# A change to a kernel

A Trainium2 kernel in raw Bass. Each change is traced through the code before it is run; then its result is given, and at the end why.

## The inputs

From the reference program:

~~~python
D_MODEL = 2048
BATCH = 1
SEQ = 256
DEPTH = 1
PLE_DIM = 256
A_HEADS = 16
A_KV_GROUPS = 4
A_REP = A_HEADS // A_KV_GROUPS
HEAD_DIM = 64
A_WIDTH = A_HEADS * HEAD_DIM
A_KV_WIDTH = A_KV_GROUPS * HEAD_DIM
CMP_LEN = 32
CMP_STRIDE = 16
CMP_RATIO = CMP_LEN // CMP_STRIDE
SEL_BLOCK = 64
SEL_TOP_N = 16
WINDOW = 512
Q_BLOCK = 128
FORCE_BONUS = 1000.0
B_WIDTH = D_MODEL // 2
B_GROUPS = 8
B_GROUP_DIM = B_WIDTH // B_GROUPS
B_CHUNK = 128
N_BRANCHES = 2
NEG = -1e30
EPS = 1e-6
IN_SPLITS = [A_WIDTH,
             6 * A_KV_WIDTH,
             3 * A_HEADS,
             A_WIDTH,
             2 * B_WIDTH,
             B_WIDTH,
             N_BRANCHES * D_MODEL]
IN_WIDTH = int(sum(IN_SPLITS))
SPLIT_IDX = [int(c) for c in np.cumsum(IN_SPLITS)[:-1]]
DEPTH_2 = 2
N_META = 16
GRID_W = 64
EPS_2 = 1e-5
N_EVEN = (DEPTH_2 + 1) // 2
N_ODD = DEPTH_2 // 2
SSD_HEAD_DIM = 64
SSD_WIDTH = D_MODEL
SSD_HEADS = SSD_WIDTH // SSD_HEAD_DIM
SSD_GROUPS = 8
SSD_STATE = 128
def setup_inputs(seed=0):
    out = dict(first_inputs(seed))
    for name, value in second_inputs(seed + 1).items():
        if name != "x":
            out[name + "_2"] = value
    return out
def setup_inputs(seed=0):
    import zlib
    import numpy as np
    out = dict(_drawn_inputs(seed))
    spreads = {}
    factors = {'cmp_pe_k': 8.0,
     'cmp_w1_k': 3.673,
     'cmp_w2_k': 3.627,
     'cmp_pe_v': 5.703,
     'ln_v_g': 7.526,
     'ln_v_b': 8.0,
     'sgu_b': 4.974,
     'e_norm_g_2': 3.155,
     'e_conv_b_2': 3.18,
     'e_ssd_norm_g_2': 4.87,
     'e_dw_b_2': 7.323,
     'e_ln_g_2': 8.0,
     'e_ln_b_2': 8.0,
     'o_norm_g_2': 8.0,
     'o_rpb_2': 8.0,
     'final_norm_g_2': 22.166,
     'e_D_2': 37.911}
    for name, (base, spread) in spreads.items():
        noise = np.random.default_rng([zlib.crc32(name.encode()), seed]).standard_normal(out[name].shape)
        drawn = base * np.exp(spread * noise) if base else spread * noise
        out[name] = __import__('jax').numpy.asarray(drawn.astype(out[name].dtype))
    for name, factor in factors.items():
        out[name] = (out[name] * factor).astype(out[name].dtype)
    return out
~~~

## The kernel

This version passes the check below. Parts that the changes do not touch are left out, as marked.

~~~python
from contextlib import ExitStack
import concourse.bass as bass
from concourse import mybir
F = mybir.dt.float32
R = mybir.dt.float32r
ALU = mybir.AluOpType
ACT = mybir.ActivationFunctionType
AX = mybir.AxisListType
ds = bass.ds
P = 128
D = 2048
DT = D // P
S1 = 256
META = 16
T2 = S1 + META
HD = 64
NEG = -1e30
UNITS = 32
HEADS, GROUPS = 16, 4
CMP_LEN, CMP_STRIDE = 32, 16
NC = S1 // CMP_STRIDE - 1
AW = HEADS * HD
# ... lines 23 to 31 left out
C_GATE = AW + 6 * GROUPS * HD
C_ZA = C_GATE + 3 * HEADS
# ... lines 34 to 50 left out
_STREAMS = [("kvc", 1, 4, 2), ("qa", 1, 4, 2), ("qb", 1, 4, 2), ("kvs", 1, 4, 2), ("gate", 0, 1, 1), ("kvw", 1, 4, 2), ("zuz", 8, 32, 16),
# ... lines 52 to 56 left out
class Stream:
    def __init__(self, name, its, chunks, pairs, c0, p0):
        self.name, self.its, self.chunks, self.pairs, self.c0, self.p0 = name, its, chunks, pairs, c0, p0
        self.end = c0 + chunks
        self.ppi = pairs // its if its else pairs
ST = {}
_c = _p = 0
for _n, _i, _k, _q in _STREAMS:
    ST[_n] = Stream(_n, _i, _k, _q, _c, _p)
# ... lines 66 to 82 left out
_done = {"dve": 0, "pool": 0}
for _c, _n in enumerate(STREAM_OF):
    for _h in range(2):
        _who = LO_OF_CHUNK.get(_c, LO_ENGINE.get(_n, "dve"))
        _done[_who] += 1
        LO.append((_who, _done[_who]))
SSD_COLS = [(0, 0, 0, T2, 528), (0, 1, P, T2, 384), (1, 0, 0, P, 256), (1, 1, 0, 2 * P, 0),
# ... lines 90 to 95 stand in the diff
    def do(self, ins):
        ins.then_inc(self.sem, 1)
        self.n += 1
    def sync(self, back=0):
        self.eng.wait_ge(self.sem, self.n - back)
def build(nc, A, out):
    with ExitStack() as ctx:
# ... lines 103 to 105 left out
        def S(name):
            if name not in sems:
                sems[name] = ctx.enter_context(nc.semaphore(name))
            return sems[name]
# ... lines 110 to 112 left out
        MH = sb("op_hi", [P, DT, T2], R)
        ML = sb("op_lo", [P, DT, T2], R)
# ... lines 115 to 122 left out
        slopes = sb("slopes", [P, HEADS])
        nslopes = sb("nslopes", [P, HEADS])
        gates = sb("gates", [P, 2, 3 * HEADS])
# ... lines 126 to 129 left out
        ps = ctx.enter_context(nc.psum_tensor("ps", [P, 8, 512], F))
        def ar(off, *dims):
            n = 1
            for d in dims:
                n *= d
            assert off + n <= AN, (off, dims)
            v = arena[:, off:off + n]
            if len(dims) == 1:
                return v
            names = "abcd"[:len(dims)]
            kw = {names[i]: dims[i] for i in range(len(dims))}
            return v.rearrange(f"p ({' '.join(names)}) -> p {' '.join(names)}", **kw)
        HID = GROUPS * NC
        SQX = ar(16724, 2, 4, T2)
        xnat = ar(14336, 2, D)
        hnat = ar(0, 2, D)
        NGR = ar(18432, P)
        GC = ar(18560, DT)
        DG = ar(18640, 2, P)
        PR = ar(11392, D)
        qkvT = ar(0, 20, S1)
# ... lines 151 to 157 stand in the diff
        W1 = [ar(6144, LP, HD), ar(10240, LP, HD)]
        W2 = [ar(5120, P), ar(5248, HD)]
        peT = ar(5376, 2, 2, LP)
        KB = [ar(18900, LP, GROUPS, NC), ar(7680, LP, GROUPS, NC)]
        GT = ar(7168, S1)
        VCB = [ar(12928, 512), ar(9216, 512)]
        Pc = ar(15424, 2, HEADS, NC)
        PcT = ar(10880, 2, 2, P)
        BC = ar(16416, 2, HEADS, NC)
        MC = ar(16896, 2, HEADS, NC)
# ... lines 168 to 187 left out
        GA = ar(2048, 16, S1)
        GB = ar(9216, 16, S1)
# ... lines 190 to 199 left out
        PH, PL = MH[:, 6:8, 0:S1], ML[:, 6:8, 0:S1]
# ... lines 201 to 242 left out
        def both(b, step, lo, n, o=slice(0, P)):
# ... lines 244 to 267 left out
        SRC = {"kvc": (W_in, AW, 0), "qa": (W_in, 0, 0), "qb": (W_in, AW // 2, 0),
               "kvs": (W_in, AW + 512, 0), "kvw": (W_in, AW + 1024, 0), "zuz": (W_in, C_ZA, 0),
# ... lines 270 to 276 left out
        hi8 = [r[:, :].rearrange("p (t n) -> p t n", t=8) for r in whi]
# ... lines 278 to 281 left out
        acc_free = S("acc_free")
# ... lines 283 to 299 left out
        def load_chunk(sp_eng, s, i, dst, src):
# ... lines 301 to 303 left out
            sp_eng.dma_start(dst, src).then_inc(landed[c % RING], 16)
        def load_stream(sp_eng, name, between=None):
            s = ST[name]
            w, col, row = SRC[name]
            per = s.chunks // s.pairs
            for i in range(s.chunks):
# ... lines 310 to 314 left out
        def split_hi(act, c, n):
# ... lines 316 to 322 left out
            nc.scalar.activation(half_view(whi[c % 2], c, n), half_view(raw[c % RING], c, n), ACT.Copy).then_inc(hi_ready, 1)
        def split_lo(eng, kind, c, n):
            if c >= CHUNKS or LO[2 * c + n][0] != kind:
                return
            own = nc.vector if kind == "dve" else nc.gpsimd
            eng.wait_ge(hi_ready, 2 * c + n + 1)
            own.tensor_tensor(half_view(wlo[c % 2], c, n), half_view(raw[c % RING], c, n), half_view(whi[c % 2], c, n).bitcast(F),
                              ALU.subtract).then_inc(lo_sem[kind], 1)
        def halves(eng, kind, c):
            for n in range(2):
                if kind == "act":
                    split_hi(eng, c, n)
                else:
                    split_lo(eng, kind, c, n)
        def pair_wait(eng, s, j):
            eng.wait_ge(half_done, 2 * (s.c0 + (j + 1) * s.chunks // s.pairs))
        def stream_side(eng, kind, name, evac=None, extra=None, pre=None):
            s = ST[name]
            per = s.chunks // s.pairs
            for i in range(s.chunks):
                if pre is not None:
                    pre(i)
                halves(eng, kind, s.c0 + i + 2)
# ... lines 346 to 348 left out
                    evac(j, (s.p0 + j) % 2)
                if extra is not None:
                    extra(i)
        def multiply(pe, s, i, n, NT, off=0, tile0=0, need=None):
            cpp = s.chunks // s.pairs
            c = s.c0 + i
            j = i // cpp
# ... lines 356 to 362 stand in the diff
                    per = 8 * cpp // groups
                    if (t - tile0) % per == 0:
                        pe.wait_ge(sem, g0 + (t - tile0) // per + 1)
            pe.wait_ge(hi_ready, 2 * c + n + 1)
# ... lines 367 to 382 stand in the diff
            for i in range(lo, s.chunks if hi is None else hi):
                for n in range(2):
                    multiply(pe, s, i, n, NT, off, tile0, need)
        def narrow(pe, name, n, NT):
            s = ST[name]
            c = s.c0
            pe.wait_ge(acc_free, s.p0 - 1)
# ... lines 390 to 394 left out
            for t in range(DT):
                xh, xl = MH[:, t, 0:NT], ML[:, t, 0:NT]
# ... lines 397 to 400 left out
        def pairof(par):
            return slice(2 * par, 2 * par + 2)
        def split_op_act(act, name, src, hi, per, free_at=0, only=None):
# ... lines 404 to 406 left out
            for g in range(n) if only is None else [only]:
                act.wait_ge(src_ready, g0 + g + 1)
                nc.scalar.activation(hi(g), src(g), ACT.Copy).then_inc(mh_ready, 1)
# ... lines 410 to 415 left out
        def op(t, NT, n=4, tile0=0, off=0):
            return lambda g: t[:, tile0 + n * g:tile0 + n * (g + 1), off:off + NT]
# ... lines 418 to 420 left out
        def hi_scaled(act, name, src, row, g, free_at):
# ... lines 422 to 424 left out
            for t in range(4 * g, 4 * g + 4):
                x = src(t)
                ins = nc.scalar.activation(MH[:, t, 0:x.shape[-1]], x, ACT.Copy, scale=PC[:, t, row:row + 1])
            ins.then_inc(mh_ready, 1)
        def lo_scaled(dve, name, src, row, g):
            g0, _ = SPL[name]
            dve.wait_ge(mh_ready, g0 + g + 1)
            for t in range(4 * g, 4 * g + 4):
                x = src(t)
                NT = x.shape[-1]
                ins = nc.vector.scalar_tensor_tensor(out=ML[:, t, 0:NT], in0=x, scalar=PC[:, t, row:row + 1],
                                                     in1=MH[:, t, 0:NT].bitcast(F), op0=ALU.mult, op1=ALU.subtract)
# ... lines 437 to 453 left out
        def _(sp_eng):
# ... lines 455 to 474 left out
            for n in ("qa", "qb", "kvs"):
# ... lines 476 to 479 left out
            for n in ("kvw", "zuz", "merge"):
# ... lines 481 to 510 left out
            load_stream(sp_eng, "z2", between=lambda i: rows_after(ST["zb2"].chunks + i))
            for n in ("oa", "ob", "v"):
                load_stream(sp_eng, n)
            def load_bias(H):
                sp_eng.wait_ge(S("bias_used"), max(0, 2 * (H // 2) - 4) + SEED)
                for t in range(4):
                    src = bass.AP(bias_dram.tensor, (t * 16 * SH + H) * 7 * 32 + (KH - 1) * 32,
                                  [[SH * 7 * 32, 16], [-32, KH], [1, P]])
                    o = HD * (t % 2)
                    nc.sync.dma_start(BIAS[H // 2 % 3][o:o + HD, t // 2, H % 2, :], src).then_inc(S(f"bias_landed_{H // 2 % 3}"), 16)
# ... lines 521 to 526 left out
            for i in range(s.chunks):
# ... lines 528 to 530 left out
            load_stream(sp_eng, "z3", between=lambda i: bias_after(s.chunks + i))
# ... lines 532 to 543 left out
        def _(pool):
# ... lines 545 to 547 left out
            def one(name, chunks=1):
                for i in range(chunks):
                    halves(pool, "pool", ST[name].c0 + i + 2)
# ... lines 551 to 565 left out
            def load_w1(j):
                nm = "kv"[j]
                landed = S(f"w1_landed_{nm}")
                for half in range(2):
                    o = slice(HD * half, HD * (half + 1))
                    nc.gpsimd.dma_start(W1[j][o], A[f"cmp_w1_{nm}"][0].rearrange("(l b) d e -> b d l e", b=2)[half]).then_inc(landed, 16)
# ... lines 572 to 574 left out
                for half in range(2 - j):
                    nc.gpsimd.dma_start(W2[j][0:HD, HD * half:HD * (half + 1)], A[f"cmp_w2_{nm}"][0]).then_inc(landed, 16)
# ... lines 577 to 589 left out
            g.do(nc.gpsimd.affine_select(out=MC, in_=MC, compare_op=ALU.is_ge, fill=0.0, base=-(CMP_LEN - 1),
                                         pattern=[[P, 2], [0, HEADS], [-CMP_STRIDE, NC]], channel_multiplier=1))
# ... lines 592 to 598 left out
            g.do(nc.gpsimd.tensor_tensor(
                BC, dcb.unsqueeze(2).to_broadcast([P, 2, HEADS, NC]),
                nslopes[:, :].unsqueeze(1).unsqueeze(3).to_broadcast([P, 2, HEADS, NC]), ALU.mult))
            g.sync()
            g.do(nc.gpsimd.affine_select(out=BC, in_=BC, compare_op=ALU.is_ge, fill=NEG, base=-(CMP_LEN - 1),
                                         pattern=[[P, 2], [0, HEADS], [-CMP_STRIDE, NC]], channel_multiplier=1))
# ... lines 605 to 607 left out
            for half in range(2):
                g.do(nc.gpsimd.memset(VCB[half], 0.0))
            g.sync()
            pool.wait_ge(S("vcn_ready"), 1)
            for h in range(HEADS):
                r = NC * (h % 8)
                nc.gpsimd.dma_start(VCB[h // 8][r:r + NC, (h % 8) * HD:(h % 8 + 1) * HD],
                                    VCN[0:NC, (h // 4) * HD:(h // 4 + 1) * HD]).then_inc(S("vcb_landed"), 16)
            side("qb")
# ... lines 617 to 619 left out
            for half in range(2):
                src = bass.AP(A["e_D_2"].tensor, half, [[0, HD], [2, DT]])
                nc.gpsimd.dma_start(Dcol[HD * half:HD * (half + 1), :], src, allow_slow_non_contiguous=True).then_inc(S("d_landed"), 16)
            for n in ("zuz", "merge"):
# ... lines 624 to 643 left out
            for i in range(ST["z2"].chunks):
                halves(pool, "pool", ST["z2"].c0 + i + 2)
# ... lines 646 to 651 left out
            for t in range(4):
                for half in range(2):
                    n = SH * 7 // 2
                    src = bass.AP(tab_dram.tensor, half * n * P + GRID - 1 + WIN0[t] - 16 * t, [[P, n], [-1, 16], [1, 32]])
                    nc.gpsimd.dma_start(bias_dram[t, :, half * n:half * n + n, :].rearrange("c h n -> h c n"), src).then_inc(S("bias_stored"), 16)
# ... lines 657 to 674 left out
            for t in range(4):
                for r in range(KH):
                    o = HD * (t % 2)
                    nc.gpsimd.dma_start(MQ[o + r:o + HD:KH, t // 2, :], MW[16 * t:16 * t + 16, WIN0[t]:WIN0[t] + 32]).then_inc(S("mask_spread"), 16)
# ... lines 679 to 688 left out
        def _(act):
# ... lines 690 to 692 left out
            def one(name, chunks=1):
                for i in range(chunks):
                    halves(act, "act", ST[name].c0 + i + 2)
            def tiles(dst, j):
                return dst[:, 2 * j:2 * j + 2, :]
            def copy_to(dst, fn, NT, scale=1.0):
                def evac(j, par):
                    nc.scalar.activation(tiles(dst, j), ps[:, pairof(par), 0:NT], fn,
                                         scale=scale).then_inc(acc_free, 1)
                return evac
            def via_tmp(fn, name, NT):
                def evac(j, par):
                    if TMPC[name] + j >= 2:
                        act.wait_ge(S("tmp_used"), TMPC[name] + j - 1)
                    nc.scalar.activation(TMP[:, par, :, 0:NT], ps[:, pairof(par), 0:NT], fn).then_inc(acc_free, 1)
# ... lines 708 to 717 left out
            def silu_hidden(j):
                act.wait_ge(S("hid_summed"), j + 1)
                nc.scalar.activation(hid[j][0:HD], ps[0:HD, 4, HID * j:HID * j + HID].rearrange("p (g n) -> p g n", g=GROUPS),
                                     ACT.Silu).then_inc(S("hid_act"), 1)
            for g_ in range(4):
                act.wait_ge(src_ready, g_ + 1)
                nc.scalar.activation(op(MH, S1)(g_), h1_psum(g_), ACT.Copy).then_inc(mh_ready, 1)
# ... lines 725 to 729 left out
            side("kvc", copy_to(qkvT[:, 8:12], ACT.Copy, S1))
            side("qa", copy_to(qkvT[:, 0:4], ACT.Copy, S1, scale=HD ** -0.5))
            side("qb", copy_to(qkvT[:, 4:8], ACT.Copy, S1, scale=HD ** -0.5),
                 extra=lambda i: silu_hidden(0) if i == 0 else None)
            silu_hidden(1)
            side("kvs", copy_to(qkvT[:, 12:16], ACT.Copy, S1))
            one("gate")
            act.wait_ge(half_done, 2 * ST["gate"].end)
            g_ = GT[0:3 * HEADS, :]
            nc.scalar.activation(g_, ps[0:3 * HEADS, 2 * (ST["gate"].p0 % 2), 0:S1], ACT.Sigmoid).then_inc(acc_free, 1)
            act.wait_ge(S("cmp_shifted"), 1)
            nc.scalar.activation(Pc, Pc, ACT.Exp).then_inc(S("cmp_exp"), 1)
            def kvw_extra(i):
                if i == 2:
                    act.wait_ge(S("pct_psum"), 1)
                    nc.scalar.activation(PcT[0:120], ps[0:120, 6, :].rearrange("p (a b n) -> p a b n", a=2, b=2),
                                         ACT.Copy).then_inc(S("pct_ready"), 1)
            side("kvw", copy_to(qkvT[:, 16:20], ACT.Copy, S1), extra=kvw_extra)
            zu = ST["zuz"]
            def zuz_to(j):
# ... lines 750 to 756 stand in the diff
                for h in range(2):
# ... lines 758 to 777 stand in the diff
                .then_inc(S("sgu_landed"), 16)
            act.wait_ge(acc_free, ST["merge"].p0)
            mg = ST["merge"]
            for m in range(mg.chunks):
                if m == 31:
                    split_op_act(act, "p", lambda gg: pT, lambda gg: PH, 1, mg.end - 1)
                    for j in range(3):
                        split_op_act(act, "oa1", op(ZA, S1, 2), op(MH, S1, 2), 4, mg.end - 1, only=j)
                if m == 0:
                    split_hi(act, mg.c0 + 2, 1)
                elif m < 31:
                    halves(act, "act", mg.c0 + m + 2)
                if m % 2 == 1:
                    j = m // 2
                    pair_wait(act, mg, j)
                    dst = GA[:, 2 * j:2 * j + 2] if j < 8 else GB[:, 2 * j - 16:2 * j - 14]
                    nc.scalar.activation(dst, ps[:, pairof((mg.p0 + j) % 2), 0:S1],
                                         ACT.Copy if j < 8 else ACT.Sigmoid).then_inc(acc_free, 1)
# ... lines 796 to 812 left out
                if m == 12:
                    for i in range(4):
                        act.wait_ge(S("vn_psum"), i + 1)
                        nc.scalar.activation(VN[:, i // 2, 4 * (i % 2):4 * (i % 2) + 4, :],
                                             ps[:, 4 + i, :].rearrange("p (a n) -> p a n", a=4), ACT.Copy).then_inc(S("vn_ready"), 1)
                if m == 17:
                    act.wait_ge(acc_free, mg.p0 + 8)
                    nc.scalar.activation(GA, GA, ACT.Sigmoid).then_inc(S("ga_sig"), 1)
            s = ST["ple"]
            for i in range(2):
                for j in range(4 * i, 4 * i + 4):
# ... lines 824 to 827 left out
                    nc.scalar.activation(PLEb[:, 2 * j:2 * j + 2, :], ps[:, pairof((s.p0 + j) % 2), 0:S1], ACT.Copy).then_inc(acc_free, 1)
                    if j < 2:
                        split_hi(act, s.c0 + 1, j)
                if i == 1:
                    split_op_act(act, "oa1", op(ZA, S1, 2), op(MH, S1, 2), 4, s.end, only=3)
                halves(act, "act", s.c0 + i + 2)
            def ob1_hi(i):
                if i < 4:
                    split_op_act(act, "ob1", op(ZB, S1, 2), op(MH, S1, 2, 8), 4, ST["ple"].end, only=i)
            side("upa", extra=ob1_hi)
            def merged_early(i):
                if i in (2, 4):
                    split_op_act(act, "merged", op(GA, S1), op(MH, S1), 4, ST["upa"].end, only=i // 2 - 1)
            side("upb", extra=merged_early)
            for gq in range(2, 4):
                split_op_act(act, "merged", op(GA, S1), op(MH, S1), 4, ST["upb"].end, only=gq)
            def x1_early(i):
                if i == 15:
                    for gq in range(2):
                        split_op_act(act, "x1", op(RES, S1, off=META), op(MH, S1), 4, ST["out1"].end - 1, only=gq)
            side("out1", pre=x1_early)
            for gq in range(2, 4):
                split_op_act(act, "x1", op(RES, S1, off=META), op(MH, S1), 4, ST["out1"].end, only=gq)
            def pgate(j, par):
                nc.scalar.activation(tiles(G2, j), ps[:, pairof(par), 0:S1], ACT.Sigmoid).then_inc(acc_free, 1)
            def x2_squares(j):
# ... lines 854 to 856 left out
                slot = 0 if j == 0 else 1 + j % 2
                nc.scalar.activation(SQP[:, slot, 0], RES[:, 2 * j:2 * j + 2, META:T2], ACT.Square)
                for k in range(2):
                    t = 2 * j + k
                    ins = nc.scalar.activation(SQP[:, slot, 1, k], RES[:, t, META:T2], ACT.Square, scale=PC[:, t, R_FINAL:R_FINAL + 1])
                ins.then_inc(S("x2_squared"), 1)
            def h2_hi(gq, free_at):
# ... lines 864 to 867 left out
                nc.scalar.activation(MH[:, 4 * gq:4 * gq + 4, 0:META], MEG[:, 4 * gq:4 * gq + 4], ACT.Copy)
                for t in range(4 * gq, 4 * gq + 4):
                    ins = nc.scalar.activation(MH[:, t, META:T2], RES[:, t, META:T2], ACT.Copy, scale=FEG[:, t:t + 1])
# ... lines 871 to 905 left out
            def h2s_early(i):
                if i == 15:
                    for gq in range(2):
                        split_op_act(act, "h2s", op(H2S, T2), op(MH, T2), 4, ST["gg"].end - 1, only=gq)
            gg = ST["gg"]
            for i in range(gg.chunks):
# ... lines 912 to 922 left out
            for gq in range(2, 4):
                split_op_act(act, "h2s", op(H2S, T2), op(MH, T2), 4, ST["gg"].end, only=gq)
# ... lines 925 to 949 left out
            def cb_rest(G):
# ... lines 951 to 957 left out
                nc.scalar.activation(CBM[0:META, at:at + META_CUT], ps[0:META, 6, T2:T2 + META_CUT], ACT.Copy).then_inc(S("cb_rest"), 1)
# ... lines 959 to 967 left out
            def zb2_to(G):
                def evac(par):
                    dst = ZB2.rearrange("p (h i) n -> p i h n", h=2)[:, ds(G + 0, 1)].rearrange("p a h n -> p (a h) n")
                    nc.scalar.activation(dst, ps[:, pairof(par), 0:T2], ACT.Copy).then_inc(acc_free, 1)
                return evac
            for pr in range(2 * SG):
                G = pr // 2
# ... lines 975 to 1061 left out
            def vo_copies(tq, part):
                for w in range(3 * part, 3 * part + 3):
                    i = 6 * tq + w
                    act.wait_ge(S("vo_psum"), i + 1)
                    if w < 4:
                        nc.scalar.activation(VO[:, w, 512 * tq:512 * tq + 512], ps[:, 4 + i % 4, :], ACT.Copy).then_inc(S("vo_ready"), 1)
                    else:
                        act.wait_ge(S("vm_zeroed"), 1)
                        o, at = (slice(0, META), slice(0, HD)) if w == 4 else (slice(96, P), slice(HD, P))
                        nc.scalar.activation(VM[o, 4 * tq:4 * tq + 4, at], ps[o, 4 + i % 4, :].rearrange("p (k n) -> p k n", k=4)[:, :, at],
                                             ACT.Copy).then_inc(S("vo_ready"), 1)
# ... lines 1073 to 1087 left out
            def pt_copies(U):
# ... lines 1089 to 1091 left out
                nc.scalar.activation(PT2[:, :], ps[:, 7, 0:P], ACT.Copy).then_inc(S("n_pt"), 1)
# ... lines 1093 to 1107 left out
            for i in range(SH + 6, SH + 16):
                if i == SH + 15:
                    for gq in range(2):
                        split_op_act(act, "o3", op(QO, S1), op(MH, S1), 4, z3.end - 1, only=gq)
                halves(act, "act", kq.c0 + i + 2)
# ... lines 1113 to 1116 left out
            for gq in range(2, 4):
                split_op_act(act, "o3", op(QO, S1), op(MH, S1), 4, z3.end, only=gq)
# ... lines 1119 to 1130 left out
            for part in range(2):
# ... lines 1132 to 1134 left out
                nc.scalar.activation(o, o, ACT.Copy, scale=small[:, 52:53]).then_inc(S("out_by_act"), 1)
        @block.vector
        def _(dve):
# ... lines 1138 to 1141 left out
            def one(name, chunks=1):
                for i in range(chunks):
                    halves(dve, "dve", ST[name].c0 + i + 2)
# ... lines 1145 to 1157 left out
            def h1_lo(g_):
                dve.wait_ge(mh_ready, g_ + 1)
                V.tensor_tensor(op(ML, S1)(g_), h1_psum(g_), op(MH, S1)(g_).bitcast(F), ALU.subtract).then_inc(ml_ready, 1)
# ... lines 1161 to 1202 left out
            def blocks(j):
                dve.wait_ge(S(f"w1_landed_{'kv'[j]}"), 16 * (8 - j))
                for gq in range(GROUPS):
                    o = slice(HD * (gq % 2), HD * (gq % 2) + HD)
                    src = qkvT[o, 8 + 2 * j + gq // 2, :]
                    for b in range(2):
                        win = bass.AP(src.tensor, src.offset + b, [src.ap[0], [CMP_STRIDE, NC], [2, LP]])
                        ins = V.tensor_tensor(KB[j][HD * b:HD * b + HD, :, gq, :].rearrange("p l n -> p n l"), win,
                                              peT[o, j, b:b + 1, :].to_broadcast([HD, NC, LP]), ALU.add)
# ... lines 1212 to 1221 left out
            side("qb", extra=value_blocks)
# ... lines 1223 to 1240 left out
            def swap_halves(br, t):
                src = qkvT[:, 12 + 4 * br + t, :]
                V.tensor_copy(KX[0:HD, 2 * br + t, :], src[HD:P])
                V.tensor_copy(KX[HD:P, 2 * br + t, :], src[0:HD]).then_inc(S("kx_ready"), 1)
            kw = ST["kvw"]
            for i in range(kw.chunks):
                halves(dve, "dve", kw.c0 + i + 2)
                if i == 0:
# ... lines 1249 to 1255 left out
                    v.do(V.tensor_copy(gates[:, :, :], ps[:, 4, 0:6 * HEADS].rearrange("p (a n) -> p a n", a=2)))
                    v.sync()
                    dve.sem_inc(S("gates_copied"), 1)
                    v.do(V.tensor_tensor(cco.rearrange("p (a h) -> p a h", a=2), cz.rearrange("p (a h) -> p a h", a=2),
                                         gates[:, :, 0:HEADS], ALU.mult))
# ... lines 1261 to 1263 left out
                    swap_halves(0, 0)
                    swap_halves(0, 1)
            dve.wait_ge(acc_free, ST["zuz"].p0)
            swap_halves(1, 0)
            for br in range(2):
                dve.wait_ge(S("vn1_psum"), br + 1)
                V.tensor_copy(Vn[:, br], ps[:, 4 + br, :].rearrange("p (a n) -> p a n", a=2)).then_inc(S("vn1_copied"), 1)
            swap_halves(1, 1)
            def attn_soft(U):
                b, n, at = U % 2, P * (U % 4 // 2 + 1), P * (U % 4 // 2)
                dve.wait_ge(S("a_scores"), U + 1)
                if U >= 2:
                    dve.wait_ge(S("a_ptpsum"), U - 1)
# ... lines 1277 to 1283 stand in the diff
            def attn_norm(U):
                b, qb, branch = U % 2, U % 4 // 2, U % 2
                n = P * (qb + 1)
                dve.wait_ge(S("a_exp"), U + 1)
                v.do(V.reciprocal(small[:, 12 + 2 * b:14 + 2 * b], small[:, 8 + 2 * b:10 + 2 * b]))
                v.sync()
                for h in range(2):
                    g = HEADS * (1 + branch) + 2 * (U // 4) + h
# ... lines 1292 to 1312 stand in the diff
                    split_op_dve(dve, "p", lambda gg: pT, lambda gg: PH, lambda gg: PL, 0)
                    for gq in range(3):
                        split_op_dve(dve, "oa1", op(ZA, S1, 2), op(MH, S1, 2), op(ML, S1, 2), gq)
                halves(dve, "dve", mg.c0 + m + 2)
                if m == 1:
                    for i in range(2):
                        dve.wait_ge(S("wst_psum"), i + 1)
# ... lines 1320 to 1335 left out
                if m == 9:
                    dve.wait_ge(S("factor_rt"), 3)
                    v.do(V.reciprocal(rstd[:, 0:S1], rstd[:, 0:S1]))
                if m == 10:
                    v.sync()
                    for t in range(8):
                        v.do(V.scalar_tensor_tensor(out=Vv[:, t, :], in0=Vv[:, t, :], scalar=PC[:, t, R_LNV:R_LNV + 1],
# ... lines 1343 to 1349 stand in the diff
                    for t in range(8):
                        V.tensor_scalar(Vv[:, t, :], Vv[:, t, :], PC[:, 8 + t, R_LNV:R_LNV + 1], None, ALU.add).then_inc(S("v_normed"), 1)
                if m in (14, 15):
                    dve.wait_ge(S("sgu_landed"), 32)
                    dve.wait_ge(S("sgu_act"), 2)
                    dve.wait_ge(S("sgu_act"), 4)
                    for i in (0, 1) if m == 14 else (2, 3):
# ... lines 1357 to 1375 left out
            def up_a(j, par):
                g_ = GA[:, tl(j), :]
                V.tensor_tensor(g_, g_, ps[:, pairof(par), 0:S1], ALU.mult).then_inc(acc_free, 1)
            def up_b(j, par):
                gb = GB[:, tl(j), :]
                ga = GA[:, tl(j), :]
                V.tensor_tensor(gb, gb, ps[:, pairof(par), 0:S1], ALU.mult).then_inc(acc_free, 1)
# ... lines 1383 to 1387 left out
            def merged_lo(gq):
                split_op_dve(dve, "merged", op(GA, S1), op(MH, S1), op(ML, S1), gq)
            one("ple")
            split_op_dve(dve, "oa1", op(ZA, S1, 2), op(MH, S1, 2), op(ML, S1, 2), 3)
            halves(dve, "dve", ST["ple"].end + 1)
            dve.wait_ge(S("ga_sig"), 1)
            def ob1_lo(i):
                if 1 <= i < 5:
                    split_op_dve(dve, "ob1", op(ZB, S1, 2), op(MH, S1, 2, 8), op(ML, S1, 2, 8), i - 1)
# ... lines 1397 to 1400 left out
            def add_res(NT, off=0, name=None):
                def evac(j, par):
                    r = RES[:, tl(j), off:off + NT]
                    ins = V.tensor_tensor(r, r, ps[:, pairof(par), 0:NT], ALU.add).then_inc(acc_free, 1)
# ... lines 1405 to 1410 left out
            def x1_lo(gq):
                split_op_dve(dve, "x1", op(RES, S1, off=META), op(MH, S1), op(ML, S1), gq)
# ... lines 1413 to 1433 left out
            def h2_lo(gq):
                g0, _ = SPL["h2"]
                dve.wait_ge(mh_ready, g0 + gq + 1)
                V.tensor_tensor(ML[:, 4 * gq:4 * gq + 4, 0:META], MEG[:, 4 * gq:4 * gq + 4], MH[:, 4 * gq:4 * gq + 4, 0:META].bitcast(F), ALU.subtract)
                for t in range(4 * gq, 4 * gq + 4):
                    ins = V.scalar_tensor_tensor(out=ML[:, t, META:T2], in0=RES[:, t, META:T2], scalar=FEG[:, t:t + 1],
                                                 in1=MH[:, t, META:T2].bitcast(F), op0=ALU.mult, op1=ALU.subtract)
# ... lines 1441 to 1473 left out
            def by_r12(dst, j, par):
                return V.tensor_tensor(dst, ps[:, pairof(par), 0:T2], rstd[:, :].unsqueeze(1).to_broadcast([P, 2, T2]), ALU.mult).then_inc(acc_free, 1)
# ... lines 1476 to 1493 left out
            def times(dst, name, NT, per=2, base=0):
                s = ST[name]
                def evac(j, par):
                    dve.wait_ge(acc_free, s.p0 + j + 1)
                    d = dst[:, tl(j), 0:NT]
# ... lines 1499 to 1740 left out
            def oa_add(j, par):
                if j == 0:
                    ya_scale()
                V.tensor_tensor(YT, ps[:, pairof(par), 0:T2], YRS.unsqueeze(1).to_broadcast([P, 2, T2]), ALU.mult).then_inc(acc_free, 1)
# ... lines 1745 to 1896 left out
            halves(dve, "dve", kq.c0 + SH + 7)
# ... lines 1898 to 1905 left out
            for i in range(SH + 6, SH + 16):
                halves(dve, "dve", kq.c0 + i + 2)
# ... lines 1908 to 1911 left out
                if i == SH + 14:
                    for gq in range(2):
                        split_op_dve(dve, "o3", op(QO, S1), op(MH, S1), op(ML, S1), gq)
            for k in (6, 7):
                gate_o(k)
            for gq in range(2, 4):
                split_op_dve(dve, "o3", op(QO, S1), op(MH, S1), op(ML, S1), gq)
# ... lines 1919 to 1929 left out
            def first_of_last(i):
                if i == o3.chunks - 1:
# ... lines 1932 to 1957 left out
        def _(pe):
# ... lines 1959 to 1992 left out
            def hidden(j):
                pe.wait_ge(S("kb_ready"), j + 1)
                for l in range(LP):
                    mm = T.matmul(ps[0:HD, 4, HID * j:HID * j + HID], W1[j][:, l, :], KB[j][:, l].rearrange("p g n -> p (g n)"),
# ... lines 1997 to 2003 left out
            stream_pe(pe, "qb", hi=1)
            hidden(0)
            stream_pe(pe, "qb", lo=1, hi=2)
            pe.wait_ge(S("hid_act"), 1)
            T.matmul(ps[:, 5, 0:HID], W2[0][0:HD, :], hid[0][0:HD].rearrange("p g n -> p (g n)"), start=True, stop=True).then_inc(S("kc_psum"), 1)
            stream_pe(pe, "qb", lo=2)
            hidden(1)
            def block_scores(at):
                qb, h = at // HEADS, at % HEADS
                o = HD * (h % 2)
                col = (HEADS // 2 * qb + h // 2) * NC
                mm = T.matmul(ps[:, 6 if h % 2 else 7, col:col + NC],
                              qkvT[o:o + HD, h // 2, P * qb:P * qb + P], KCD[o:o + HD, h // 4, :], start=True, stop=True)
                if at >= 2 * HEADS - 2:
                    mm.then_inc(S("sc_psum"), 1)
            for i in range(4):
                for n in range(2):
                    multiply(pe, ST["kvs"], i, n, S1)
# ... lines 2022 to 2024 left out
                    for at in range(5 * (2 * i + n - 1), min(5 * (2 * i + n), 2 * HEADS)):
# ... lines 2026 to 2028 left out
            for gq in range(GROUPS):
                mm = T.matmul(ps[0:NC, 5, 256 + HD * gq:256 + HD * gq + HD], hid[1][0:HD, gq, :], W2[1][0:HD, :], start=True, stop=True)
            mm.then_inc(S("vc_psum"), 1)
            narrow(pe, "gate", 3 * HEADS, S1)
            stream_pe(pe, "kvw", hi=1)
            pe.wait_ge(acc_free, ST["kvw"].p0)
            for qb in range(2):
                mm = T.transpose(ps[:, 4, 3 * HEADS * qb:3 * HEADS * (qb + 1)], GT[0:3 * HEADS, P * qb:P * qb + P],
                                 ident[0:3 * HEADS, 0:3 * HEADS])
# ... lines 2038 to 2040 left out
            for half in range(2):
                for qb in range(2):
                    mm = T.transpose(ps[0:120, 6, (2 * half + qb) * P:(2 * half + qb + 1) * P],
                                     Pc[:, qb, 8 * half:8 * half + 8, :].rearrange("p h n -> p (h n)"), ident[:, :])
            mm.then_inc(S("pct_psum"), 1)
            stream_pe(pe, "kvw", lo=3)
            pe.wait_ge(S("pct_ready"), 1)
            pe.wait_ge(S("vcb_landed"), 16 * HEADS)
            zu, mg = ST["zuz"], ST["merge"]
            multiply(pe, zu, 0, 0, S1)
            pe.wait_ge(S("vcn_ready"), 1)
            pe.wait_ge(S("gates_copied"), 1)
            pe.wait_ge(acc_free, zu.p0)
            for br in range(2):
                for tt in range(2):
                    for j in range(2):
                        mm = T.transpose(ps[:, 4 + br, 256 * tt + P * j:256 * tt + P * j + P],
                                         qkvT[:, 14 + 4 * br + j, P * tt:P * tt + P], ident[:, :])
                mm.then_inc(S("vn1_psum"), 1)
# ... lines 2060 to 2103 stand in the diff
                else:
                    pe.wait_ge(S("pct_ready"), 1)
                for h in range(2):
# ... lines 2107 to 2118 stand in the diff
                            mm = T.transpose(ps[:, 6 + i, P * k:P * k + P], WS[:, 4 * i + k, :], ident[:, :])
                        mm.then_inc(S("wst_psum"), 1)
                if m == 4:
                    pe.wait_ge(S("v_added"), 1)
                    T.matmul(ps[:, 4, 0:S1], ones[:, :], VSUM[:, 0], start=True, stop=True).then_inc(S("v_moments"), 1)
                if m == 8:
                    pe.wait_ge(S("v_added"), 2)
                    T.matmul(ps[:, 5, 0:S1], ones[:, :], VSUM[:, 1], start=True, stop=True).then_inc(S("v_moments"), 1)
# ... lines 2127 to 2204 left out
            def beside(i, n):
                if i < s.chunks:
                    multiply(pe, s, i, n, T2)
                else:
                    multiply(pe, ST["z2"], i - s.chunks, n, T2)
# ... lines 2210 to 2223 left out
            for i, n in ((0, 0), (0, 1), (1, 0)):
                multiply(pe, s, i, n, T2)
# ... lines 2226 to 2228 left out
            for pr in range(2 * SG):
                G = pr // 2
# ... lines 2231 to 2239 left out
                for i, (d, st, lo, hi, at) in enumerate(SSD_COLS):
                    n = P if st < 2 else META
                    for b in range(2):
                        h = 2 * (pr % 2) + b
                        mm = T.matmul(ps[HD * b:HD * b + HD, 4 + pr % 2, lo:hi], XNAT[0:n, st, HD * h:HD * h + HD],
# ... lines 2245 to 2248 left out
            multiply(pe, ST["z2"], 1, 1, T2)
            stream_pe(pe, "z2", NT=T2, lo=2)
            cf = NORM["cf"]
            for i in range(ST["oa"].chunks):
# ... lines 2253 to 2274 left out
            for i in range(ST["v"].chunks):
# ... lines 2276 to 2365 left out
~~~

## The check

Each version is built for the chip and then run in the instruction-level simulator with its race detector on. The run must end, and the outputs must be finite and agree with the reference within bounds. A version can fail by a data race, a semaphore race, a deadlock, NaN or inf, wrong values, a read of memory that it has not written, or a refusal by the build. The simulator fills memory that was never written with NaN and refuses most reads of bytes that still belong to an earlier tile.

## Change 1, to the kernel above

~~~diff
--- before.py
+++ after.py
@@ -90,6 +90,8 @@
             (1, 2, 0, T2, 816), (0, 2, 2 * P, T2, 800)]
 META_CUT = 512 - T2
 TMPC = {"gg": 0, "z2": 8}
+ONE_BANK = ("zuz",)
+TURN_AFTER = (2, 3, 5, 6)
 class Steps:
     def __init__(self, eng, sem):
         self.eng, self.sem, self.n = eng, sem, 0
@@ -151,7 +153,11 @@
         Vn = ar(5120, 2, 2, S1)
         KX = ar(6144, 4, S1)
         SOb = ar(9856, 2, 2, S1)
-        PTb = ar(2048, 2, 512)
+        PTb = [ar(3584, 2, S1), ar(2048, 2, 512)]
+        def a_bank(U, h):
+            qb, branch = U % 4 // 2, U % 2
+            n = P * (qb + 1)
+            return ps[:, 1 + 2 * h if qb else 4 + h, n * branch:n * branch + n]
         DM = ar(19860, 384)
         OA = ar(11392, 8, S1)
         LP = CMP_LEN // 2
@@ -356,7 +362,8 @@
             b = 2 * ((s.p0 + j) % 2)
             if n == 0 and i % cpp == 0 and s.p0 + j >= 2:
                 pe.wait_ge(acc_free, s.p0 + j - 1)
-            o = ps[:, b + n, 0:NT]
+            joint = s.name in ONE_BANK
+            o = ps[:, b, NT * n:NT * n + NT] if joint else ps[:, b + n, 0:NT]
             def group_wait(sem, t):
                 if need is not None and n == 0 and j == 0:
                     g0, groups = SPL[need]
@@ -367,16 +374,18 @@
             for k in range(8):
                 t = tile0 + 8 * (i % cpp) + k
                 group_wait(ml_ready if need == "h1" else mh_ready, t)
-                nc.tensor.matmul(o, hi8[c % 2][:, k, n * P:(n + 1) * P], MH[:, t, off:off + NT], start=(i % cpp == 0 and k == 0), stop=False)
+                nc.tensor.matmul(o, hi8[c % 2][:, k, n * P:(n + 1) * P], MH[:, t, off:off + NT],
+                                 start=(i % cpp == 0 and k == 0 and not (joint and n)), stop=False, skip_group_check=joint)
             for k in range(8):
                 t = tile0 + 8 * (i % cpp) + k
                 group_wait(ml_ready, t)
-                nc.tensor.matmul(o, hi8[c % 2][:, k, n * P:(n + 1) * P], ML[:, t, off:off + NT], start=False, stop=False)
+                nc.tensor.matmul(o, hi8[c % 2][:, k, n * P:(n + 1) * P], ML[:, t, off:off + NT], start=False, stop=False,
+                                 skip_group_check=joint)
             lo_wait(pe, c, n)
             for k in range(8):
                 t = tile0 + 8 * (i % cpp) + k
                 mm = nc.tensor.matmul(o, lo8[c % 2][:, k, n * P:(n + 1) * P], MH[:, t, off:off + NT],
-                                      start=False, stop=(i % cpp == cpp - 1 and k == 7))
+                                      start=False, stop=(i % cpp == cpp - 1 and k == 7), skip_group_check=joint)
             mm.then_inc(half_done, 1)
         def stream_pe(pe, name, NT=S1, off=0, tile0=0, need=None, lo=0, hi=None):
             s = ST[name]
@@ -750,7 +759,7 @@
                 t = 2 * j
                 dst = ZA[:, t:t + 2] if t < 8 else UV[:, t - 8:t - 6] if t < 24 else ZB[:, t - 24:t - 22]
                 pair_wait(act, zu, j)
-                nc.scalar.activation(dst, ps[:, pairof((zu.p0 + j) % 2), 0:S1], ACT.Copy).then_inc(acc_free, 1)
+                nc.scalar.activation(dst, ps[:, 2 * ((zu.p0 + j) % 2), :].rearrange("p (a n) -> p a n", a=2), ACT.Copy).then_inc(acc_free, 1)
             def attn_exp(U):
                 b, n = U % 2, P * (U % 4 // 2 + 1)
                 act.wait_ge(S("a_negmax"), U + 1)
@@ -758,20 +767,30 @@
                     ins = nc.scalar.activation(SOb[:, b, h, 0:n], SOb[:, b, h, 0:n], ACT.Exp, bias=small[:, 2 * b + h:2 * b + h + 1],
                                                accum_out=small[:, 8 + 2 * b + h:9 + 2 * b + h])
                 ins.then_inc(S("a_exp"), 1)
+            def attn_pt(U):
+                act.wait_ge(S("a_ptpsum"), U + 1)
+                if U >= 4:
+                    act.wait_ge(S("a_pv"), U // 4)
+                qb = U % 4 // 2
+                nc.scalar.activation(PTb[qb][:, U % 2, :], ps[:, 6, 0:S1 * (qb + 1)], ACT.Copy).then_inc(S("a_pt"), 1)
             split_hi(act, zu.c0 + 2, 0)
             for U in range(UNITS):
+                i, slot = U // 4, U % 4
                 split_hi(act, zu.c0 + U + 2, 1)
                 if U % 2 == 1:
                     zuz_to(U // 2)
-                if U == 0:
-                    attn_exp(0)
-                if U + 1 < UNITS:
-                    attn_exp(U + 1)
-                act.wait_ge(S("a_ptpsum"), U + 1)
-                if U >= 2:
-                    act.wait_ge(S("a_pv"), U - 1)
-                m = S1 * (U % 4 // 2 + 1)
-                nc.scalar.activation(PTb[:, U % 2, 0:m], ps[:, 6, 0:m], ACT.Copy).then_inc(S("a_pt"), 1)
+                if slot == 0:
+                    attn_exp(4 * i)
+                    attn_exp(4 * i + 1)
+                if slot == 1:
+                    attn_pt(4 * i)
+                    attn_exp(4 * i + 2)
+                    attn_pt(4 * i + 1)
+                if slot == 2:
+                    attn_exp(4 * i + 3)
+                    attn_pt(4 * i + 2)
+                if slot == 3:
+                    attn_pt(4 * i + 3)
                 split_hi(act, zu.c0 + U + 3, 0)
             nc.scalar.dma_start(WS, A["sgu_w"][0].rearrange("g t s -> t g s")).then_inc(S("sgu_landed"), 16)
             nc.scalar.dma_start(SGB, bass.AP(A["sgu_b"].tensor, 0, [[0, P], [1, BG * P]]).rearrange("p (g t) -> p g t", g=BG)) \
@@ -1277,7 +1296,7 @@
                 for h in range(2):
                     H = 2 * (U // 4) + h
                     ins = V.scalar_tensor_tensor(out=SOb[:, b, h, 0:n], in0=DM[:, at:at + n], scalar=nslopes[:, H:H + 1],
-                                                 in1=ps[:, 4 + h, 0:n], op0=ALU.mult, op1=ALU.add)
+                                                 in1=a_bank(U, h), op0=ALU.mult, op1=ALU.add)
                 ins.then_inc(S("a_biased"), 1)
                 dve.wait_ge(S("a_biased"), U + 1)
                 V.tensor_reduce(small[:, 2 * b:2 * b + 2], SOb[:, b, :, 0:n], AX.X, ALU.max, negate=True).then_inc(S("a_negmax"), 1)
@@ -1292,21 +1311,30 @@
                     ins = V.tensor_scalar(SOb[:, b, h, 0:n], SOb[:, b, h, 0:n], small[:, 12 + 2 * b + h:13 + 2 * b + h],
                                           gates[:, qb, g:g + 1], ALU.mult, ALU.mult)
                 ins.then_inc(S("a_norm"), 1)
-            def attn_take(U):
-                i, qb = U // 4, U % 4 // 2
-                dve.wait_ge(S("a_pv"), U + 1)
-                at = P * (U % 4 // 2)
-                V.tensor_copy(OA[:, i, P * qb:P * qb + P], ps[:, 7, at:at + P]).then_inc(S("a_acc"), 1)
-            attn_soft(0)
-            attn_norm(0)
+            def attn_take(i):
+                dve.wait_ge(S("a_pv"), i + 1)
+                V.tensor_copy(OA[:, i, :], ps[:, 7, 0:S1]).then_inc(S("a_acc"), 1)
             for U in range(UNITS):
-                if U + 1 < UNITS:
-                    attn_soft(U + 1)
-                halves(dve, "dve", ST["zuz"].c0 + U + 2)
-                if U + 1 < UNITS:
-                    attn_norm(U + 1)
-                if U % 2 == 1:
-                    attn_take(U)
+                i, slot, c = U // 4, U % 4, ST["zuz"].c0 + U + 2
+                if slot == 0:
+                    attn_soft(4 * i)
+                    attn_soft(4 * i + 1)
+                split_lo(dve, "dve", c, 0)
+                if slot == 0:
+                    if i:
+                        attn_take(i - 1)
+                    attn_norm(4 * i)
+                if slot == 1:
+                    attn_soft(4 * i + 2)
+                split_lo(dve, "dve", c, 1)
+                if slot == 0:
+                    attn_norm(4 * i + 1)
+                if slot == 1:
+                    attn_soft(4 * i + 3)
+                    attn_norm(4 * i + 2)
+                if slot == 2:
+                    attn_norm(4 * i + 3)
+            attn_take(UNITS // 4 - 1)
             mg = ST["merge"]
             for m in range(mg.chunks):
                 if m == 31:
@@ -1343,7 +1371,7 @@
                                                     in1=rstd[:, 0:S1], op0=ALU.mult, op1=ALU.mult))
                 if m == 12:
                     dve.wait_ge(S("sgu_act"), 3)
-                    dve.wait_ge(S("a_acc"), UNITS // 2)
+                    dve.wait_ge(S("a_acc"), UNITS // 4)
                     V.tensor_tensor(ZA, ZA, OA, ALU.mult).then_inc(S("oa_gated"), 1)
                 if m == 11:
                     v.sync()
@@ -2060,44 +2088,22 @@
             multiply(pe, zu, 0, 1, S1)
             for n in ("y_psum", "n_scores", "n_pv", "n_ptpsum", "n_pt", "y_used"):
                 pe.sem_inc(S(n), SEED)
-            def a_scores(U):
-                i, qb, branch = U // 4, U % 4 // 2, U % 2
-                G, n = i // 2, P * (qb + 1)
-                pe.wait_ge(S("kx_ready"), 2 if branch == 0 else 3 + G // 2)
-                if U == 0:
+            def a_scores(i):
+                G = i // 2
+                pe.wait_ge(S("kx_ready"), 3 + G // 2)
+                if i == 0:
                     pe.wait_ge(S("vn1_copied"), 2)
                 else:
-                    pe.wait_ge(S("a_biased"), U)
-                for h in range(2):
-                    o = HD * h
-                    kt = qkvT[o:o + HD, 12 + 4 * branch + G // 2, :] if G % 2 == h else KX[o:o + HD, 2 * branch + G // 2, :]
-                    mm = T.matmul(ps[:, 4 + h, 0:n], qkvT[o:o + HD, i, P * qb:P * qb + P], kt[:, 0:n], start=True, stop=True)
-                mm.then_inc(S("a_scores"), 1)
-            def a_sums(U):
-                i, qb, branch = U // 4, U % 4 // 2, U % 2
-                G, at = i // 2, P * qb
-                pe.wait_ge(S("a_pt"), U + 1)
-                pe.wait_ge(S("a_acc"), U // 2)
-                if branch == 0:
-                    if U == 0:
-                        pe.wait_ge(S("pct_ready"), 1)
-                        pe.wait_ge(S("vcb_landed"), 16 * HEADS)
-                    T.matmul(ps[:, 7, at:at + P], VCB[i // 4][0:120, P * (i % 4):P * (i % 4) + P], PcT[0:120, i // 4, qb, :],
-                             start=True, stop=False)
-                for k in range(qb + 1):
+                    pe.wait_ge(S("a_biased"), 4 * i)
+                for U in range(4 * i, 4 * i + 4):
+                    qb, branch = U % 4 // 2, U % 2
                     for h in range(2):
                         o = HD * h
-                        mm = T.matmul(ps[o:o + HD, 7, at:at + P], Vn[:, branch, k, HD * G:HD * G + HD],
-                                      PTb[:, U % 2, P * (h * (qb + 1) + k):P * (h * (qb + 1) + k) + P],
-                                      start=False, stop=(branch == 1 and k == qb))
-                mm.then_inc(S("a_pv"), 1)
-            a_scores(0)
-            for U in range(UNITS):
+                        kt = qkvT[o:o + HD, 12 + 4 * branch + G // 2, :] if G % 2 == h else KX[o:o + HD, 2 * branch + G // 2, :]
+                        mm = T.matmul(a_bank(U, h), qkvT[o:o + HD, i, P * qb:P * qb + P], kt[:, 0:P * (qb + 1)], start=True, stop=True)
+                    mm.then_inc(S("a_scores"), 1)
+            def a_turn(U):
                 b, blocks = U % 2, U % 4 // 2 + 1
-                if U + 1 < UNITS:
-                    a_scores(U + 1)
-                nxt, at = (zu, U + 1) if U + 1 < zu.chunks else (mg, 0)
-                multiply(pe, nxt, at, 0, S1)
                 pe.wait_ge(S("a_norm"), U + 1)
                 if U >= 1:
                     pe.wait_ge(S("a_pt"), U)
@@ -2107,12 +2113,38 @@
                     for k in range(blocks):
                         mm = T.transpose(ps[:, 6, P * (blocks * h + k):P * (blocks * h + k) + P], SOb[:, b, h, P * k:P * k + P], ident[:, :])
                 mm.then_inc(S("a_ptpsum"), 1)
-                multiply(pe, nxt, at, 1, S1)
-                a_sums(U)
+            def a_sums(i):
+                G = i // 2
+                pe.wait_ge(S("a_pt"), 4 * i + 4)
+                pe.wait_ge(S("a_acc"), i)
+                if i == 0:
+                    pe.wait_ge(S("pct_ready"), 1)
+                    pe.wait_ge(S("vcb_landed"), 16 * HEADS)
+                T.matmul(ps[:, 7, 0:S1], VCB[i // 4][0:120, P * (i % 4):P * (i % 4) + P],
+                         PcT[0:120, i // 4].rearrange("p a n -> p (a n)"), start=True, stop=False, skip_group_check=True)
+                for U in range(4 * i, 4 * i + 4):
+                    qb, branch = U % 4 // 2, U % 2
+                    for k in range(qb + 1):
+                        for h in range(2):
+                            o = HD * h
+                            mm = T.matmul(ps[o:o + HD, 7, P * qb:P * qb + P], Vn[:, branch, k, HD * G:HD * G + HD],
+                                          PTb[qb][:, branch, P * (h * (qb + 1) + k):P * (h * (qb + 1) + k) + P],
+                                          start=False, stop=(branch == 1 and k == qb), skip_group_check=True)
+                mm.then_inc(S("a_pv"), 1)
+            a_scores(0)
+            for i in range(UNITS // 4):
+                for half in range(8):
+                    at = 4 * i + half // 2 + 1
+                    multiply(pe, *((zu, at) if at < zu.chunks else (mg, 0)), half % 2, S1)
+                    if half + 1 in TURN_AFTER:
+                        a_turn(4 * i + TURN_AFTER.index(half + 1))
+                a_sums(i)
+                if i + 1 < UNITS // 4:
+                    a_scores(i + 1)
             for m in range(1, mg.chunks):
                 stream_pe(pe, "merge", lo=m, hi=m + 1)
                 if m == 1:
-                    pe.wait_ge(S("a_acc"), UNITS // 2)
+                    pe.wait_ge(S("a_acc"), UNITS // 4)
                     pe.wait_ge(S("sgu_landed"), 32)
                     for i in range(2):
                         for k in range(4):
~~~

### Trace

1. The hunks, in order.
 - Constants `ONE_BANK = ("zuz",)` and `TURN_AFTER = (2, 3, 5, 6)`.
 - `PTb` becomes two views, at 3584 (512 words) and 2048 (1024 words). `a_bank(U, h)` puts scores in banks 4+h for `qb` 0 and banks 1 and 3 for `qb` 1, with the branch choosing the column half.
 - `multiply`: for zuz both halves share bank `b`, columns `NT*n`; `n` = 1 drops `start`.
 - Activation engine: `zuz_to` reads one bank; `attn_pt` is split out, waiting on `a_pv >= U // 4`; the loop is reordered in fours.
 - Vector engine: `attn_soft` reads `a_bank`; `attn_take(i)` runs once per four units; splits and norms are interleaved; the `a_acc` total becomes 8.
 - PE: `a_scores(i)` issues four units at once; `a_turn`, `a_sums(i)` and a new loop follow; the `a_acc` wait at merge `m == 1` becomes `UNITS // 4`.

2. Joint zuz bank. The earlier streams give `p0` = 2+2+2+2+1+2 = 11 and `c0` = 21, if the printed list starts at kvc. There are 32 chunks and 16 pairs, so `cpp` = 2. Pair j=0 has b=2, j=1 has b=0, and the last, j=15 (26), has b=0. Does `n` = 1 without `start` add to stale data? Chunk 2j issues `n` = 0 with `start` first; the Trainium skill's PSUM page says `first_mm` clears the bits of the whole 2 KiB bank in the written quadrants, and that a later group there on disjoint columns overwrites. `n` = 1 covers columns 256:512, disjoint from 0:256. The values are right.

3. Reuse of banks 0 and 2. Pair j waits `acc_free >= p0 + j - 1`, so the pair two back is evacuated. `ps[:, 2 * ((zu.p0 + j) % 2), :]` rearranged to [128,2,256] matches `dst`. This closes.

4. Banks 1 and 3 handed to scores. kvw pair 9 used 2,3 and pair 10 used 0,1. `pe.wait_ge(acc_free, zu.p0)` (11) precedes `a_scores(0)`, so both are evacuated. At the end, merge pair 27 uses banks 2,3; its `n` = 1 half is at i=7, half=7. `a_turn(31)` runs after half 5 and waits `a_norm >= 32`, which follows `attn_soft(31)`, the last reader of bank 3. Bank 1 is next used by merge pair 28, later still. This closes.

5. `PTb[0]` at 3584..4096 lies in `qkvT = ar(0, 20, S1)`, tiles 14 and 15. Are they still needed? Keys are tiles 12,13 and 16,17; tiles 14,15 are values, read only by the printed transposes `qkvT[:, 14 + 4 * br + j, ...]` into `Vn`. Those precede `a_scores(0)` on the PE, and `attn_pt(0)` waits `a_ptpsum`, incremented after them. `PTb[1]` at 2048..3072 is the old place. GA (2048 on) is first written after merge chunk 1, behind `a_sums(7)`. This closes.

6. Deadlock, middle trip i, chunks relative to `c0`.
 - Vector slot 0: `soft(4i)` and `soft(4i+1)` need `a_ptpsum` 4i-1 and 4i, from the previous group's turns. Splits of chunk 4i+2 and norms 4i, 4i+1 follow.
 - PE: halves 0,1 are chunk 4i+1; `a_turn(4i)` needs `a_norm` 4i+1. Half 2 is chunk 4i+2, split in slot 0; `a_turn(4i+1)` needs `a_pt` 4i+1.
 - Activation slot 1: `zuz_to(2i)` needs chunk 4i+1, then `attn_pt(4i)`, `exp(4i+2)` on `negmax` 4i+3, then `attn_pt(4i+1)`. Vector slot 1 gives `soft(4i+2)` on `a_ptpsum` 4i+1.
 - `soft(4i+3)` needs turn 4i+1. Half 4 (chunk 4i+3) was split in slot 1; `a_turn(4i+2)` needs norm 4i+2, issued in slot 1. Slot 2 gives norm 4i+3 for `a_turn(4i+3)`.
 - `a_sums(i)` needs `a_pt` 4i+4, given by slot 3; `a_acc >= i` comes from `attn_take(i-1)` in slot 0.
 For i=0, `a_acc` 0 and `a_biased` are trivially met; for i=7 chunk 32 becomes merge 0 and `attn_take(7)` follows the loop. No cycle.

7. `SOb`, `small` and `PTb` slots. `SOb[b]` is rewritten by `soft(U)` after turn U-2. `small[8+2b]` is rewritten by `exp(4i+2)`, which waits on a `negmax` issued after norm 4i. `PTb[qb][:, branch]` is rewritten only after `a_pv >= i`. All ordered.

8. `a_sums(i)` bank 7. One `start` matmul over [128, 256] clears and sets the bits, then column-tile matmuls accumulate on P*qb. `attn_take(i)` waits `a_pv` i+1, and `a_sums(i+1)` waits `a_acc` i+1. `PcT` columns are in `qb` order and contiguous. No overlap between reader and writer.

9. Score banks within a group. In `a_scores(i)` the only Vector wait is ahead of the loop: `pe.wait_ge(S("a_biased"), 4 * i)`. For i=0 the stream is: U=0 writes bank 4 columns 0:128, bank 5 columns 0:128, `mm.then_inc(S("a_scores"), 1)`; then U=1 immediately writes bank 4 columns 128:256 and bank 5 columns 128:256; then U=2 and U=3 go to banks 1 and 3. Can the reader of U=0 run during U=1's writes? `attn_soft(0)` does `dve.wait_ge(S("a_scores"), U + 1)`, that is 1, then reads `a_bank(0, 0)` = bank 4 columns 0:128. Nothing makes it wait for count 2, and nothing makes U=1's matmul wait for `a_biased` 1.

10. Does disjointness of columns excuse this? The PSUM page says TensorE writing and VectorE reading one bank × quadrant at once raises `PSUM_COLLISION`, disjoint columns included, and that guarding goes by bank × quadrant. Both accesses cover all 128 partitions. The removed `a_scores(U)` held `a_biased` at U before each unit, so the old order excluded it.

11. Other pairs in that pattern. U=4i+1 is the last of its group in banks 4 and 5, so `soft(4i+1)` is safe until the next `a_scores`, which waits `a_biased`. `soft(4i+2)` reads banks 1 and 3 after `a_ptpsum` 4i+1, whose turn is issued behind all four score units, so it is ordered. Only `soft(4i)` against unit 4i+1 is open, for every i from 0 to 7. For i > 0 the vector engine can already be waiting at `soft(4i)` when the count arrives, with the next matmul directly behind it.

12. Operands. `scalar_tensor_tensor` has a single PSUM input, `in1`; the row tiles of the two heads stay in different banks (4/5 and 1/3). `skip_group_check` is an option that the printed lines only pass on. No refusal is visible.

13. Weighing. Values, slots and waits otherwise close. The one open fault is the unordered bank 4 and 5 access in step 9, met first at i=0. Whether the detector judges by bank or by bytes decides it; the check names bank conflicts as data races. The forecast is a data race, with a pass as the remaining possibility.

Verdict before the run: it fails with a data race (chance of passing: 36 in 100).

### Result

The version failed with a data race.

~~~text
PsumBankConflict: PSUM bank conflict (core 0): DVE READ(ps) and the earlier PE WRITE(ps) both use PSUM bank 4, partitions 0-31, and nothing orders them: the earlier instruction is PE instruction #1197 and engine DVE is only synchronized with PE instructions through #1196.
Prior Instruction I-10746 :  PE Matmult out=[dt.float32@ps_set+2176:[[4096, 128], [1, 128]]] in=[dt.float32@arena_set+4096:[[20352, 64], [1, 128]], dt.float32@arena_set:[[20352, 64], [1, 128]]] start_tensor_calc=True stop_tensor_calc=True tile_size=(64, 128) tile_position=(0, 0) 
Current Instruction I-4757 : DVE TensorScalarPtr wait:S[a_scores]>=1 out=[dt.float32@arena_set+9856:[[20352, 128], [1, 128]]] in=[dt.float32@arena_set+19860:[[20352, 128], [1, 128]], dt.float32@nslopes_set:[[16, 128], [1, 1]], dt.float32@ps_set+2048:[[4096, 128], [1, 128]]] op0=AluOpType.mult reverse0=False op1=AluOpType.add reverse1=False apply_transpose=False is_tensor_scalar_addr=False is_scalar_tensor_tensor=True is_tensor_tensor_scan=False negate_second_output=False 
~~~

## Trying a fix

Step 9 found this fault: DVE instruction I-4757, released by `a_scores>=1`, reads bank 4, and PE instruction #1197, the second unit's matmul, writes bank 4 past the synchronized #1196. A repair must hold each reader until both units sharing its banks are written; the one wait in `attn_soft` covers all.

~~~diff
--- before.py
+++ after.py
@@ -1291,5 +1291,5 @@
             def attn_soft(U):
                 b, n, at = U % 2, P * (U % 4 // 2 + 1), P * (U % 4 // 2)
-                dve.wait_ge(S("a_scores"), U + 1)
+                dve.wait_ge(S("a_scores"), U // 2 * 2 + 2)
                 if U >= 2:
                     dve.wait_ge(S("a_ptpsum"), U - 1)
~~~

The even unit now waits for its odd partner's scores, so no PE write to banks 4 and 5, or 1 and 3, remains while they are read. `a_scores(i)` issues all four units with no wait between them, so the higher count cannot deadlock, and its maximum is 32, exactly what PE supplies. The next group stays behind `a_biased`. What remains is a second fault in the reordered loops or left-out lines; a pass is more likely. Chance of passing: 83 in 100.

The patched version passed the check.

The run confirms that the higher count closes the conflict without a deadlock and that no second fault appears in this check; the patched version was not run on a chip. The patch cures the fault. The try's "must" is too strong: unit 4i+1's matmuls could instead wait until `a_biased` shows that unit 4i's read is over, as the old code did. The patch gives up the overlap of unit 4i's biasing with unit 4i+1's score matmuls. For units 4i+2 and 4i+3 the new count asks for nothing that the `a_ptpsum` wait had not already secured.

## Why change 1 failed

The rule that decides the case is that accesses of two engines to PSUM are kept apart by bank and quadrant, not by bytes. The Trainium skill's PSUM page states it. Before the change, each unit after the first waited for `a_biased` at `U` before its matmuls, so the previous unit's read was over.

A chip would be exposed too: that page reports `PSUM_COLLISION`, status 1004 and mostly wrong read data when such accesses overlap. Not run on a chip.

The trace in hindsight. Steps 9 to 11 decided it, with the right pair of units, and their finding holds.

One slip: step 10 says the removed code "held `a_biased` at U before each unit". For U = 0 it waited on `vn1_copied` instead; the finding is unaffected. Step 9 has a like slip: its "only Vector wait" leaves out `kx_ready` and, for i = 0, that `vn1_copied` stands in place of `a_biased`.

Step 13 left open "Whether the detector judges by bank or by bytes"; the message settles it as bank and partitions. Its remark that "the check names bank conflicts as data races" is not so: the printed check names data races and does not mention banks. Step 12 saw no refusal, and the version did build and reach the race detector. Step 11's ordering for banks 1 and 3 fits the patched version's pass, though that version's wait now orders those reads directly as well.

To carry over. When a change issues several matmul units ahead and packs two of them into one PSUM bank, check that every read by another engine is ordered against every write to that bank and quadrant, not only the write of the columns it reads: either the reader's semaphore count covers the write, or the write waits for the read.
